# A change to a kernel

A Trainium2 kernel in Tile. Each change is traced through the code before it is run; then its result is given, and at the end why.

## The reference

~~~python
import jax, jax.numpy as jnp
from jax import lax
import numpy as np
D_MODEL = 1024
BATCH = 1
SEQ = 2048
DEPTH = 1
CHUNK = 64
Q_BLOCK = 128
N_HEADS = 8
D_LATENT = D_MODEL // 8
V_HEAD_DIM = 64
ATTN_WIDTH = N_HEADS * V_HEAD_DIM
IDX_HEADS = 8
IDX_DIM = 64
TOPK_MAX = 256
POOL_WINDOWS = (2, 4, 8, 16)
N_POOL_GROUPS = 4
POOL_WIDTH = D_MODEL // 2
POOL_GROUP = POOL_WIDTH // N_POOL_GROUPS
ROPE_THETA = 500000.0
ROPE_FRACTION = 4
D_FF = 11 * D_MODEL // 4
CONV_WIDTH = 3
LN_EPS = 1e-5
ALPHA = (2.0 * DEPTH) ** 0.25
BETA = (8.0 * DEPTH) ** -0.25
PROJ_SIZES = (N_HEADS * D_LATENT,
              D_LATENT,
              IDX_HEADS * IDX_DIM,
              IDX_HEADS,
              IDX_DIM,
              POOL_WIDTH,
              2 * D_MODEL)
PROJ_WIDTH = sum(PROJ_SIZES)
PROJ_SPLITS = tuple(int(v) for v in np.cumsum(PROJ_SIZES)[:-1])
kernel_name = "hybrid_sparse_pool_convffn_deepnorm"
def layer_norm(x, g, b):
    xf = x.astype(jnp.float32)
    mu = jnp.mean(xf, axis=-1, keepdims=True)
    var = jnp.mean(jnp.square(xf - mu), axis=-1, keepdims=True)
    return ((xf - mu) * lax.rsqrt(var + LN_EPS)).astype(x.dtype) * g + b
def rope_cos_sin(positions, dim):
    half = dim // ROPE_FRACTION // 2
    inv_freq = ROPE_THETA ** (-jnp.arange(half, dtype=jnp.float32) / half)
    ang = positions.astype(jnp.float32)[..., None] * inv_freq
    return jnp.cos(ang), jnp.sin(ang)
def apply_partial_rope(x, cos, sin):
    half = cos.shape[-1]
    r = 2 * half
    if x.ndim == 4:
        cos, sin = cos[:, :, None, :], sin[:, :, None, :]
    cos, sin = cos.astype(x.dtype), sin.astype(x.dtype)
    x1, x2 = x[..., :half], x[..., half:r]
    return jnp.concatenate([x1 * cos - x2 * sin, x2 * cos + x1 * sin, x[..., r:]], axis=-1)
def sparse_indexed_attention(q, k_lat, v_lat, q_idx, w_idx, k_idx):
    B, S, H, DL = q.shape
    topk = min(TOPK_MAX, S // 4)
    n_blocks = S // Q_BLOCK
    key_chunk = jnp.arange(S) // CHUNK
    attn_scale = DL ** -0.5
    idx_scale = IDX_DIM ** -0.5
    head_w_scale = IDX_HEADS ** -0.5
    gather = jax.vmap(lambda table, ids: table[ids])
    def one_block(blk):
        start = blk * Q_BLOCK
        qb = lax.dynamic_slice_in_dim(q, start, Q_BLOCK, axis=1)
        qib = lax.dynamic_slice_in_dim(q_idx, start, Q_BLOCK, axis=1)
        wib = lax.dynamic_slice_in_dim(w_idx, start, Q_BLOCK, axis=1)
        q_chunk = (start + jnp.arange(Q_BLOCK)) // CHUNK
        admissible = key_chunk[None, :] <= q_chunk[:, None]
        rel = jax.nn.relu(jnp.einsum('bqhd,bsd->bqhs', qib, k_idx).astype(jnp.float32) * idx_scale)
        idx_score = jnp.einsum('bqh,bqhs->bqs', wib.astype(jnp.float32) * head_w_scale, rel)
        idx_score = jnp.where(admissible[None], idx_score, -jnp.inf)
        _, sel = lax.top_k(idx_score, topk)
        valid = (sel // CHUNK) <= q_chunk[None, :, None]
        k_sel = gather(k_lat, sel)
        v_sel = gather(v_lat, sel)
        s = jnp.einsum('bqhd,bqkd->bqhk', qb, k_sel).astype(jnp.float32) * attn_scale
        s = jnp.where(valid[:, :, None, :], s, -jnp.inf)
        p = jax.nn.softmax(s, axis=-1).astype(v_sel.dtype)
        return jnp.einsum('bqhk,bqkd->bqhd', p, v_sel)
    out = lax.map(one_block, jnp.arange(n_blocks))
    return jnp.transpose(out, (1, 0, 2, 3, 4)).reshape(B, S, H, DL)
def multiscale_pool(u, w_pool, pool_scale):
    B, S, _ = u.shape
    cs = jnp.cumsum(u.astype(jnp.float32), axis=1)
    t = jnp.arange(S)
    means = []
    for g, w in enumerate(POOL_WINDOWS):
        csg = cs[..., g * POOL_GROUP:(g + 1) * POOL_GROUP]
        lagged = jnp.pad(csg, ((0, 0), (w, 0), (0, 0)))[:, :S]
        count = jnp.minimum(t + 1, w).astype(jnp.float32)[None, :, None]
        means.append((csg - lagged) / count)
    pooled = jnp.concatenate(means, axis=-1).astype(u.dtype) - u
    grouped = pooled.reshape(B, S, N_POOL_GROUPS, POOL_GROUP)
    mixed = jnp.einsum('bsgc,gcd->bsgd', grouped, w_pool).reshape(B, S, POOL_WIDTH)
    return mixed * pool_scale
def conv_ffn(x, conv_w, conv_b, w_up, w_down):
    h = x @ w_up
    h = lax.conv_general_dilated(h, conv_w[:, None, :], window_strides=(1,),
                                 padding=[(CONV_WIDTH - 1, 0)],
                                 dimension_numbers=('NWC', 'WIO', 'NWC'),
                                 feature_group_count=2 * D_FF) + conv_b
    gate, val = jnp.split(h, 2, axis=-1)
    return (jax.nn.silu(gate) * val) @ w_down
def setup_inputs(seed: int = 0) -> dict:
    key = jax.random.key(seed)
    ks = jax.random.split(key, 18)
    def nrm(k, shape, scale):
        return jax.random.normal(k, shape, jnp.float32) * scale
    x = nrm(ks[0], (BATCH, SEQ, D_MODEL), 1.0)
    offsets = jax.random.randint(ks[1], (BATCH, 1), 0, 4096, dtype=jnp.int32)
    positions = (offsets + jnp.arange(SEQ, dtype=jnp.int32)[None, :]).astype(jnp.int32)
    return {
        "x": x,
        "positions": positions,
        "w_in": nrm(ks[2], (DEPTH, D_MODEL, PROJ_WIDTH), D_MODEL ** -0.5),
        "w_uv": nrm(ks[3], (DEPTH, N_HEADS, D_LATENT, V_HEAD_DIM), D_LATENT ** -0.5),
        "w_attn_branch": nrm(ks[4], (DEPTH, ATTN_WIDTH, D_MODEL), ATTN_WIDTH ** -0.5),
        "w_pool": nrm(ks[5], (DEPTH, N_POOL_GROUPS, POOL_GROUP, POOL_GROUP), POOL_GROUP ** -0.5),
        "pool_scale": 1.0 + nrm(ks[6], (DEPTH, POOL_WIDTH), 0.1),
        "w_pool_branch": nrm(ks[7], (DEPTH, POOL_WIDTH, D_MODEL), POOL_WIDTH ** -0.5),
        "w_out": nrm(ks[8], (DEPTH, D_MODEL, D_MODEL), BETA * D_MODEL ** -0.5),
        "ln1_g": 1.0 + nrm(ks[9], (DEPTH, D_MODEL), 0.02),
        "ln1_b": nrm(ks[10], (DEPTH, D_MODEL), 0.02),
        "conv_w": nrm(ks[11], (DEPTH, CONV_WIDTH, 2 * D_FF), CONV_WIDTH ** -0.5),
        "conv_b": nrm(ks[12], (DEPTH, 2 * D_FF), 0.01),
        "w_ffn_up": nrm(ks[13], (DEPTH, D_MODEL, 2 * D_FF), D_MODEL ** -0.5),
        "w_ffn_down": nrm(ks[14], (DEPTH, D_FF, D_MODEL), BETA * D_FF ** -0.5),
        "ln2_g": 1.0 + nrm(ks[15], (DEPTH, D_MODEL), 0.02),
        "ln2_b": nrm(ks[16], (DEPTH, D_MODEL), 0.02),
    }
def reference(x, positions, w_in, w_uv, w_attn_branch, w_pool, pool_scale, w_pool_branch,
              w_out, ln1_g, ln1_b, conv_w, conv_b, w_ffn_up, w_ffn_down, ln2_g, ln2_b):
    B, S, _ = x.shape
    cos_q, sin_q = rope_cos_sin(positions, D_LATENT)
    cos_i, sin_i = rope_cos_sin(positions, IDX_DIM)
    for l in range(DEPTH):
        proj = x @ w_in[l]
        q, c_kv, q_idx, w_idx, k_idx, pool_in, gate_logits = jnp.split(proj, PROJ_SPLITS, axis=-1)
        q = apply_partial_rope(q.reshape(B, S, N_HEADS, D_LATENT), cos_q, sin_q)
        k_lat = apply_partial_rope(c_kv, cos_q, sin_q)
        q_idx = apply_partial_rope(q_idx.reshape(B, S, IDX_HEADS, IDX_DIM), cos_i, sin_i)
        k_idx = apply_partial_rope(k_idx, cos_i, sin_i)
        attn = sparse_indexed_attention(q, k_lat, c_kv, q_idx, w_idx, k_idx)
        attn = jnp.einsum('bshd,hde->bshe', attn, w_uv[l]).reshape(B, S, ATTN_WIDTH)
        branch_a = attn @ w_attn_branch[l]
        branch_b = multiscale_pool(pool_in, w_pool[l], pool_scale[l]) @ w_pool_branch[l]
        gate_a, gate_b = jnp.split(jax.nn.sigmoid(gate_logits), 2, axis=-1)
        mixed = (gate_a * branch_a + gate_b * branch_b) @ w_out[l]
        x = layer_norm(ALPHA * x + mixed, ln1_g[l], ln1_b[l])
        ffn = conv_ffn(x, conv_w[l], conv_b[l], w_ffn_up[l], w_ffn_down[l])
        x = layer_norm(ALPHA * x + ffn, ln2_g[l], ln2_b[l])
    return x
_drawn_inputs = setup_inputs
def setup_inputs(seed=0):
    import zlib
    import numpy as np
    out = dict(_drawn_inputs(seed))
    spreads = {}
    factors = {'ln1_g': 2.723, 'ln1_b': 2.801, 'conv_b': 8.0, 'ln2_g': 2.865, 'ln2_b': 2.858}
    for name, (base, spread) in spreads.items():
        noise = np.random.default_rng([zlib.crc32(name.encode()), seed]).standard_normal(out[name].shape)
        drawn = base * np.exp(spread * noise) if base else spread * noise
        out[name] = __import__('jax').numpy.asarray(drawn.astype(out[name].dtype))
    for name, factor in factors.items():
        out[name] = (out[name] * factor).astype(out[name].dtype)
    return out
~~~

## The kernel

This version passes the check below. Parts that the changes do not touch are left out, as marked.

~~~python
import heapq
import math
from contextlib import ExitStack
import concourse.bass as bass
import concourse.tile as tile
from concourse import mybir
from concourse.masks import make_identity
from concourse._compat import with_exitstack
F32 = mybir.dt.float32
F32R = mybir.dt.float32r
BF16 = mybir.dt.bfloat16
F16 = mybir.dt.float16
I32 = mybir.dt.int32
AF = mybir.ActivationFunctionType
OP = mybir.AluOpType
PSUM = bass.MemoryType.PSUM
S, D = 2048, 1024
P = 128
NB = S // P
G = 512
NG = S // G
RB = G // P
# ... lines 23 to 29 left out
DFF = 2816
NF = DFF // P
# ... lines 32 to 35 left out
ROT = 16
# ... lines 37 to 59 left out
NSTEP = 7
STEP = 2.72
PERIOD = NSTEP * STEP
# ... lines 63 to 133 left out
class Weights:
# ... lines 135 to 158 left out
    def keep(self, i):
        self.kept[i] = []
        for pair, ap in zip(self.parts[i], self.specs[i]):
            dst = [self.k.DT(list(ap.shape), name="wp") for _ in pair]
# ... lines 163 to 179 left out
    def get(self, i, ahead=3):
        self.split(i)
        for j in range(1, ahead + 1):
            self.load(i + j)
        self.split(i + 1)
        if self.period and i < self.period and self.period < len(self.specs):
            self.keep(i)
        return self.parts.pop(i)
class Kern:
    def __init__(self, ctx, tc, a, out):
# ... lines 190 to 202 left out
        self.pre = self.rowpool.enter_context(tc.tile_pool(name="pre", bufs=8))
# ... lines 204 to 228 left out
    def PS2(self, shape=(P, 1024)):
# ... lines 230 to 237 left out
        return self.rows8.tile(shape, dt, tag="rows", name=self._name("i"))
# ... lines 239 to 251 left out
    def PS3(self, shape=(P, 2, 512)):
# ... lines 253 to 274 left out
    def mm3(self, ps, ah, al, bh, bl, first, last, onto=False):
# ... lines 276 to 279 left out
    def store(self, dst, src):
        self.stores.append((dst, src))
    def after(self, n, f):
# ... lines 283 to 289 left out
    def when(self, time, f):
# ... lines 291 to 418 left out
        self.d_x1 = [self.DT([P, D], name="x1") for _ in range(NB)]
# ... lines 420 to 470 left out
    def proj_t(self, ps, w, pairs=range(DC // 2)):
# ... lines 472 to 478 left out
    def proj_r(self, ps, w, rb, n, pairs=range(DC // 2)):
# ... lines 480 to 506 left out
    def proj_index(self, g, done):
        nc = self.nc
        if g < 2:
            rows = [self.pre.tile([P, 704], F32, tag="pre", name=self._name("pre")) for _ in range(RB)]
        else:
            rows = [self.T([P, 704]) for _ in range(RB)]
        self.rows[g] = rows
# ... lines 514 to 557 left out
    def finish_index(self, g):
        nc = self.nc
        rows = self.rows.pop(g)
        krs, kds = self.M([P, RB, DL]), self.M([P, RB, 2, ID])
        for rb in range(RB):
# ... lines 563 to 583 left out
        for rb in range(RB):
# ... lines 585 to 595 left out
    def proj_q(self, g):
        nc = self.nc
        base = g * self.nab + 4
        bs = slice(g * RB, (g + 1) * RB)
        for c in range(4):
            w = self.ab.get(base + c)
            rows = self.T([P, RB, 256])
            def rotate(c=c, rows=rows):
                v = rows.rearrange("p b (h d) -> p b h d", d=DL)
                cs, sn = (t[:, bs, None, :].to_broadcast([P, RB, 2, ROT]) for t in (self.cos, self.sin))
# ... lines 606 to 619 left out
    def store_q(self):
        g, c, rows = self.qpend.pop(0)
        for i in range(2):
# ... lines 623 to 625 left out
            def copy(i=i, ps=ps):
# ... lines 627 to 630 left out
    def proj_pool(self, g):
        nc = self.nc
        base = g * self.nab
# ... lines 634 to 655 left out
    def window(self, g, k, u, win):
        nc = self.nc
        st = {"cur": u, "s": 1}
# ... lines 659 to 661 left out
        def add():
            cur, s = st["cur"], st["s"]
            nxt = self.T([P, HALO + G])
            lo = HALO - (win - 2 * s)
            nc.gpsimd.tensor_tensor(nxt[:, lo:], cur[:, lo:], cur[:, lo - s:HALO + G - s], op=OP.add)
            st["cur"], st["s"] = nxt, 2 * s
# ... lines 668 to 670 left out
        def less():
            cur = st["cur"]
            p = st["p"] = self.M([P, G])
            nc.vector.scalar_tensor_tensor(p, cur[:, HALO:], 1.0 / win, u[:, HALO:], op0=OP.mult, op1=OP.subtract)
            if g == 0:
                t = self.sml([P, HALO], tag="head")
                nc.gpsimd.tensor_tensor(t[:, :win], cur[:, HALO:HALO + win], self.rcount[:, :win], op=OP.mult)
                nc.gpsimd.tensor_tensor(p[:, :win], t[:, :win], u[:, HALO:HALO + win], op=OP.subtract)
            self.when(max(self.clocks.dve, self.clocks.pool if g == 0 else 0), high)
        def high():
            t = st["t"] = self.T([P, 2, G], F32R)
            nc.scalar.activation(t[:, 0], st["p"], AF.Copy)
            self.when(self.clocks.act, low)
        def low():
            t = self.pooled[k] = st["t"]
            nc.vector.tensor_tensor(t[:, 1], st["p"], t[:, 0].bitcast(F32), op=OP.subtract)
# ... lines 687 to 690 left out
    def pool_map(self, k):
# ... lines 692 to 695 left out
        ps = self.PS1()
# ... lines 697 to 699 left out
        self.evict(("act", lambda: nc.scalar.activation(o[:, 0], ps, AF.Identity, scale=sc)),
                   ("dve", lambda: nc.vector.scalar_tensor_tensor(
                       o[:, 1], ps, sc, o[:, 0].bitcast(F32), op0=OP.mult, op1=OP.subtract)))
        self.pm.append(o)
    def proj_gates(self, g):
        nc = self.nc
        base = g * self.nab + 8
        self.pm = []
        for j in range(4):
            while self.lazy:
                self.lazy_step()
            for i in range(2):
                w = self.ab.get(base + 2 * j + i)
# ... lines 713 to 716 left out
                def gate(dst=self.d_gm[g][:, 2 * j + i, 0], ps=ps):
                    ga = self.M([P, G])
                    nc.scalar.activation(ga, ps, AF.Sigmoid)
                    nc.scalar.dma_start(dst, ga)
# ... lines 721 to 725 left out
        base += DC
        for j in range(4):
# ... lines 728 to 737 left out
            for i in range(2):
                w = self.ab.get(base + 3 * j + i)
                ps = self.PS1()
                yield from self.proj_t(ps, w)
                def gate(ps=ps, gates=gates):
                    gb = self.M([P, G])
                    nc.scalar.activation(gb, ps, AF.Sigmoid)
                    gates.append(gb)
# ... lines 746 to 751 left out
            (wh, wl), = self.ab.get(base + 3 * j + 2)
            for i in range(2):
# ... lines 754 to 760 left out
                def branch(i=i, j=j, ps=ps, gates=gates):
                    nc.vector.tensor_tensor(gates[i], ps, gates[i], op=OP.mult)
                    self.store(self.d_gm[g][:, 2 * j + i, 1], gates[i])
# ... lines 764 to 770 left out
    def queries(self, b):
# ... lines 772 to 776 left out
        nc.vector.tensor_copy(qd, row.rearrange("p (h d) -> p h d", d=ID)[:, :, None, :]
                              .to_broadcast([P, IH, 2, ID]))
# ... lines 779 to 781 left out
        ps = self.PS2([P, IH, P])
# ... lines 783 to 791 left out
        nc.vector.tensor_tensor(lo, ps, hi.bitcast(F32), op=OP.subtract)
# ... lines 793 to 795 left out
    def index_scores(self, g):
# ... lines 797 to 799 left out
        def piece(row, wsc, h, lo, hi):
            nch = 1 if hi - lo <= 512 else 2
            cw = (hi - lo) // nch
            ps = self.PS2([P, 2, 512])
# ... lines 804 to 807 left out
            def relu():
                rl = self.T([P, nch, cw])
                nc.scalar.activation(rl, ps[:, :nch, :cw], AF.Relu, scale=ID ** -0.5)
                held[0] = self.clocks.act
                self.when(self.clocks.act, lambda: add(rl.rearrange("p c w -> p (c w)")))
            def add(rl):
                if h == 0:
                    nc.vector.tensor_scalar(row[:, lo:hi], rl, wsc, None, op0=OP.mult)
                else:
                    nc.vector.scalar_tensor_tensor(row[:, lo:hi], rl, wsc, row[:, lo:hi], op0=OP.mult, op1=OP.add)
                left[0] -= 1
# ... lines 819 to 821 left out
            self.when(self.clocks.pe + 0.25, relu)
# ... lines 823 to 855 left out
    def select(self, blocks):
# ... lines 857 to 863 left out
        def count(k, i, c):
# ... lines 865 to 867 left out
            if k:
                nc.scalar.activation(out, x, AF.Sign, bias=f, scale=-1.0, accum_out=c[:, i:i + 1])
# ... lines 870 to 909 left out
        def signs():
            for bit in range(31, -1, -1):
                for k in range(1, len(sets)):
# ... lines 913 to 918 left out
                    self.when(self.clocks.act, lambda k=k, bit=bit: settle(k, bit))
# ... lines 920 to 934 left out
        for k, half in enumerate((sets[0], [b for one in sets[1:] for b in one])):
# ... lines 936 to 941 left out
            for i, b in enumerate(half):
# ... lines 943 to 947 left out
            t0, tn, st = (self.sml([P, 4], tag=x)[:, :nh] for x in ("t0", "tn", "st"))
            nc.vector.tensor_scalar(fx, cg, TOPK - 0.5, None, op0=OP.is_gt)
            nc.vector.scalar_tensor_tensor(ab, f, -1.0, f, op0=OP.mult, op1=OP.max)
            nc.vector.scalar_tensor_tensor(st, ab, ULP, fx, op0=OP.mult, op1=OP.mult)
            nc.vector.tensor_tensor(t0, f, st, op=OP.add)
# ... lines 953 to 958 left out
            def sign(i):
                N = P * (half[i] + 1)
                sg = self.T([P, N], F16)
                nc.scalar.activation(sg, self.I[half[i]], AF.Sign, bias=tn[:, i:i + 1])
                signed.append((sg, self.clocks.act))
            sign(0)
            for i, b in enumerate(half):
# ... lines 966 to 975 left out
                nc.vector.scalar_tensor_tensor(nd, cu[:, N - 1:N], fx[:, i:i + 1], cg[:, i:i + 1],
                                               op0=OP.mult, op1=OP.subtract)
                nc.vector.tensor_scalar(nd, nd, float(TOPK), None, op0=OP.add)
                nc.vector.tensor_scalar(eq, cu, nd, None, op0=OP.is_gt)
                nc.vector.tensor_tensor(sg, sg, eq, op=OP.subtract)
                m = self.T([P, N], BF16)
                nc.vector.tensor_scalar(m, sg, -0.25, MASKED, op0=OP.is_lt, op1=OP.mult)
                self.store(self.d_msk[b], m)
# ... lines 984 to 1009 left out
        g, rb = divmod(b, RB)
# ... lines 1011 to 1024 left out
    def scores(self, b, hf):
# ... lines 1026 to 1031 left out
        elif b + 1 < NB:
# ... lines 1033 to 1038 left out
        st = self.unit[(b, hf)] = {"p": [], "sum": self.sml([P, 4, 2], tag="ssum", bufs=10), "np": npc}
        cost = 12.0 * N * 0.00042
        for h4 in range(4):
# ... lines 1042 to 1045 left out
            for pc in range(npc):
                n = min(1024, N - pc * 1024)
                ps = self.PS2()
# ... lines 1049 to 1053 left out
                nc.vector.tensor_tensor_reduce(s, ps[:, :n], m[:, pc * 1024:pc * 1024 + n], scale=1.0, scalar=-3e38,
# ... lines 1055 to 1062 left out
            for pc, (s, n) in enumerate(ps_):
                nc.scalar.activation(s, s, AF.Exp, bias=mx[:, 0:1], scale=SCALE, accum_out=st["sum"][:, h4, pc:pc + 1])
            st["p"].append([s for s, _ in ps_])
            yield 1.0 / (4 * npc)
        r = self.sml([P, 4], tag="rinv", bufs=10)
        if npc == 2:
            nc.vector.tensor_tensor(r, st["sum"][:, :, 0], st["sum"][:, :, 1], op=OP.add)
            nc.vector.reciprocal(r, r)
        else:
            nc.vector.reciprocal(r, st["sum"][:, :, 0])
        st["r"] = r
    def values(self, b, hf):
        nc = self.nc
        st = self.unit.pop((b, hf))
        acc = []
        def av(kb, pt):
            if kb == 0:
                acc.append(self.PS1())
            self.mm3(acc[0], self.vh[kb // 8][:, kb % 8], self.vl[kb // 8][:, kb % 8], pt[:, 0], pt[:, 1],
                     kb == 0, kb == b)
            if kb == b:
# ... lines 1084 to 1087 left out
                rs.append(st["r"])
                o = self.T([P, 4, P])
                nc.scalar.activation(o.rearrange("p h q -> p (h q)"), acc[0], AF.Copy)
                self.split(oh[:, :, i], ol[:, :, i], o, pool=PB <= b < NB - 1)
                if i == 1:
                    r = self.M([P, 2, 4, VD])
                    for n, v in enumerate(rs):
                        nc.gpsimd.tensor_copy(r[:, n], v.unsqueeze(2).to_broadcast([P, 4, VD]))
                    self.tails.append([TLAG, lambda: tail(oh, ol, r)])
        def tail(oh, ol, r):
# ... lines 1098 to 1111 left out
            self.store(self.d_at[g][:, 2 * hf:2 * hf + 2, rb * P:(rb + 2) * P], at.rearrange("p j i q -> p j (i q)"))
        for kb in range(b + 1):
            ps = self.PS1([P, 4, P])
            for h4 in range(4):
                p = st["p"][h4][kb // 8]
# ... lines 1117 to 1152 left out
    def scores_to(self, target):
        while not self.sdone and self.spos < target - 1e-6:
            step = next(self.schain, None)
# ... lines 1156 to 1159 left out
    def attention(self):
        tpos = 0
        sums = self.combine_w()
        for u, (b, hf) in enumerate(self.units):
# ... lines 1164 to 1167 left out
            for _ in self.values(b, hf):
                tpos += 1
                self.ahead(tpos)
                if tpos > 24 and tpos % 4 == 0:
                    next(sums, None)
# ... lines 1173 to 1175 left out
    def load_norm(self, g, b):
        t = []
        for n in (g, b):
            v = self.T([P, D])
# ... lines 1180 to 1182 left out
    def moments(self, y):
        nc = self.nc
        st = self.sml([P, 2, nc.vector.BN_STATS_DIM], tag="bn")
        for i in range(2):
            nc.vector.bn_stats(st[:, i], y[:, i * 512:(i + 1) * 512])
        mv = self.sml([P, nc.vector.BN_AGGR_DIM], tag="mv")
        nc.vector.bn_aggr(mv, st)
        return mv
    def layer_norm(self, y, gb):
# ... lines 1192 to 1196 left out
        nc.vector.scalar_tensor_tensor(y, y, mv[:, 0:1], gb[0], op0=OP.subtract, op1=OP.mult)
        nc.vector.scalar_tensor_tensor(y, y, r, gb[1], op0=OP.mult, op1=OP.add)
# ... lines 1199 to 1205 left out
    def mix_load(self, w, k, pool):
        t = self.T([P, D])
# ... lines 1208 to 1217 left out
    def transpose_x1(self, b, y):
        ps = self.PS3([P, DC, P]) if self.p3 else self.PS2([P, DC, P])
# ... lines 1220 to 1223 left out
        rb = b % RB
        self.nc.scalar.dma_start(self.d_x1T[b // 8][:, b // RB % 2, :, rb * P:(rb + 1) * P], t)
        self.nc.scalar.dma_start(self.d_x1[b], y)
    def combine_x(self, hf):
# ... lines 1228 to 1236 left out
        for k in range(4):
            u, v = nxt
            b11, b12, b21, b22 = u[:, 0], u[:, 1], v[:, 0], v[:, 1]
            nc.vector.tensor_tensor(b11, b12, b11, op=OP.subtract)
# ... lines 1241 to 1243 left out
            nc.vector.tensor_tensor(b12, b22, b12, op=OP.subtract)
            yield
            nc.vector.tensor_tensor(b22, b22, b11, op=OP.subtract)
            yield
            nc.vector.tensor_tensor(b21, b21, b22, op=OP.subtract)
            self.store(self.d_c[hf][:, 0:2, k], u)
            self.store(self.d_c[hf][:, 2:4, k], v)
            yield
    def combine_w(self):
        nc = self.nc
        w = self.a["w_ffn_down"][0]
        for j in range(NF // 2):
            b11, b12, b21, b22 = t = [self.M([P, 512]) for _ in range(4)]
            nc.sync.dma_start(self.d_wd[j], w[2 * j * P:2 * (j + 1) * P].rearrange("(a p) c -> a p c", p=P))
            for i, o in enumerate(t):
# ... lines 1259 to 1262 left out
            nc.gpsimd.tensor_tensor(b11, b12, b11, op=OP.subtract)
            nc.gpsimd.tensor_tensor(b12, b22, b12, op=OP.subtract)
            yield
            nc.gpsimd.tensor_tensor(b22, b22, b11, op=OP.subtract)
            nc.gpsimd.tensor_tensor(b21, b21, b22, op=OP.subtract)
            yield
            for i, o in enumerate(t):
                self.store(self.d_wt[j][:, i], o)
            yield
    def mix_out(self):
# ... lines 1273 to 1279 left out
        def load_gm(n):
            if n < NG * DC:
                gm = [self.M([P, G]) for _ in range(2)]
                for i, t in enumerate(gm):
# ... lines 1284 to 1289 left out
        for g in range(NG):
            at = [self.split_new(t) for t in nxt]
            mixed = []
            for dc in range(DC):
# ... lines 1294 to 1296 left out
                cs = slice(dc * P, (dc + 1) * P)
                for k in range(4):
                    wh, wl = self.wab[k]
                    self.mm3(ps, wh[:, cs], wl[:, cs], at[k // 2][0][:, k % 2], at[k // 2][1][:, k % 2],
# ... lines 1301 to 1310 left out
            if g == 0:
                gb = self.load_norm("ln1_g", "ln1_b")
            ys = []
            for rb in range(RB):
                y = self.T([P, D])
                b = g * RB + rb
                nc.sync.dma_start(y, self.a["x"][0, b * P:(b + 1) * P, :])
                ys.append(y)
# ... lines 1319 to 1328 left out
            for rb, c in order:
                r = slice(rb * P, (rb + 1) * P)
                cs = slice(c * 512, (c + 1) * 512)
# ... lines 1332 to 1336 left out
                nc.vector.scalar_tensor_tensor(ys[rb][:, cs], ys[rb][:, cs], ALPHA, ps, op0=OP.mult, op1=OP.add)
                if c:
                    b = g * RB + rb
                    self.layer_norm(ys[rb], gb)
                    self.after(5 if rb > 1 and g + 1 == NG else 3 if rb + 1 < RB else 4, lambda b=b, y=ys[rb]: self.transpose_x1(b, y))
# ... lines 1342 to 1346 left out
    def up_load(self, q):
        if q >= 2 * NF or q in self.uraw:
            return
        j, part = divmod(q % NF, 2)
# ... lines 1351 to 1373 left out
    def up_lo(self, q, name):
        w = self.uparts[q, name]
        self.nc.gpsimd.tensor_tensor(w[1], self.up_block(q, name), w[0].bitcast(F32), op=OP.subtract)
# ... lines 1377 to 1384 left out
    def x_split(self, hf, p):
        nc = self.nc
        out = self.xs[hf, p] = []
        for lo in self.xraw1.pop((hf, p)):
            hi = self.T([P, 2, G], F32R)
            nc.scalar.activation(hi, lo.bitcast(F32), AF.Copy)
            nc.vector.tensor_tensor(lo, lo.bitcast(F32), hi.bitcast(F32), op=OP.subtract)
            out.append((hi, lo))
    def ffn_ahead(self):
        nc = self.nc
        rows = self.M([2 * NF, 4, P])
        nc.sync.dma_start(rows[:, :3], self.a["conv_w"][0].rearrange("t (n p) -> n t p", p=P))
        nc.sync.dma_start(rows[:, 3], self.a["conv_b"].rearrange("o (n p) -> (o n) p", p=P))
        for n in range(8):
            self.emit((n - 7) * 5.44)
            yield
            if n == 0:
                self.cw = self.C([P, 4, 2 * NF], name="cw")
                ps = self.PS1([P, 4, P])
                for t in range(4):
                    nc.tensor.transpose(ps[:, t, :2 * NF], rows[:, t], self.ident[:2 * NF, :2 * NF])
                nc.vector.tensor_copy(self.cw, ps[:, :, :2 * NF])
    def at(self, time, f, *args):
        self.plan.append((time, len(self.plan), f, args))
    def emit(self, until):
        while self.plan and self.plan[0][0] < until:
            _, _, f, args = self.plan.pop(0)
            f(*args)
    def norm_stages(self, y, gb, act, dst):
        nc = self.nc
        mu, v, r, t = (self.sml([P, 1], tag=x, bufs=6) for x in ("nm", "nv", "nr", "nt"))
        if act != "dve":
            s, q = (self.sml([P, 1], tag=x) for x in ("ls", "lq"))
            junk = self.M([P, D], BF16)
            nc.scalar.activation(junk, y, AF.Copy, accum_out=s)
            nc.vector.tensor_scalar(mu, s, -1.0 / D, None, op0=OP.mult)
            yield
            junk = self.M([P, D], BF16)
            nc.scalar.activation(junk, y, AF.Square, bias=mu, accum_out=q)
            nc.vector.tensor_scalar(v, q, 1.0 / D, EPS, op0=OP.mult, op1=OP.add)
        else:
            mv = self.moments(y)
            nc.vector.tensor_scalar(v, mv[:, 1:2], EPS, None, op0=OP.add)
# ... lines 1428 to 1449 stand in the diff
                self.emit((n + 1) * STEP - 0.001)
                yield STEP
            self.emit(1e9)
        for _ in range(3):
            yield 0
        self.last_rows()
    def plan_ffn(self):
        self.ab, self.quads, self.u2, self.u3 = {}, {}, {}, {}
        self.hl = self.C([P, 2 * NF, 2], name="hl")
        self.he = self.C([P, 2 * NF, 2], name="he")
        half = NF * PERIOD + DSTEPS * STEP
        for hf in range(2):
            self.plan_up(hf, hf * half)
            self.plan_down(hf, hf * half + NF * PERIOD)
        self.plan.sort()
    def plan_up(self, hf, base):
        at = self.at
        lo = {"A11": -5.4, "S2": -2.8, "S3": -1.5, "S1": -0.2, "A12": 2.4, "A22": 3.7, "S4": 5.0}
        hi = {"A11": -7.5, "S2": -5.3, "S1": -4.6, "S3": -2.7, "A12": 0.1, "A22": 0.6, "S4": 3.4}
        for r in range(NF):
            q = hf * NF + r
            t = base + r * PERIOD
            if q == 0:
                at(-42, self.up_load, 0)
            at(max(t - 27, base - 20 if hf == 0 else t - 27), self.up_load, q)
            for when, *args in ((-8.0, "S1", "A21", "A22", OP.add), (-6.7, "S2", "S1", "A11", OP.subtract),
                                (-4.1, "S3", "A11", "A21", OP.subtract), (1.1, "S4", "A12", "S2", OP.subtract)):
                at(t + when, self.up_sum, q, *args)
            for name in hi:
                at(t + hi[name], self.up_hi, q, name)
                at(t + lo[name], self.up_lo, q, name)
            for p in range(NSTEP):
                at(t + p * STEP, self.up_product, q, p)
            for p, when in ((0, 1.0), (1, 2.0), (2, 3.15), (3, 4.0), (5, 6.0), (6, 7.18)):
                at(t + when * STEP + 0.01, self.up_post, q, p)
            for i, when in ((1, 17.0), (0, 20.2)):
                at(t + when, self.conv_first, q, i)
            for i, when in ((1, 18.2), (0, 21.5)):
                at(t + when, self.conv_second, q, i)
            for i, when in ((1, 20.2), (0, 22.8)):
                at(t + when, self.conv_third, q, i)
            for i, when in ((1, 22.4), (0, 24.2)):
                at(t + when, self.silu, q, i)
            if q % 2:
                for i, when in ((1, 25.2), (0, 26.4)):
                    at(t + when, self.gated, q, i)
                for n, when in ((0, 27.8), (1, 31.2)):
                    at(t + when, self.hidden_sums, q, n)
                    at(t + when + 2.8, self.hidden_store, q, n)
# ... lines 1499 to 1505 stand in the diff
        if hf == 0:
# ... lines 1507 to 1513 stand in the diff
            new = self.PS3 if q % 2 != hf else self.PS2
            self.quads[q] = [new([P, 2, 512]) for _ in range(2)]
        f0, f1 = self.quads[q]
        dst = (f0[:, 0], f1[:, 1], f1[:, 0], f0[:, 1], f0[:, 0], f1[:, 0], f0[:, 1])[p]
        w = self.uparts.pop((q, ("A11", "S2", "S3", "S1", "A12", "A22", "S4")[p]))
        made = self.made[q, p] = []
        for k in range(4):
            xh, xl = self.xs[hf, p][k // 2]
            made += self.mm3(dst, w[0][:, k], w[1][:, k], xh[:, k % 2], xl[:, k % 2], p < 4 and k == 0, k == 3, p > 3)
    def up_post(self, q, p):
        nc = self.nc
        f0, f1 = self.quads[q]
        if p == 0:
            u2 = self.u2[q] = self.M([P, 512])
            nc.scalar.activation(u2, f0[:, 0], AF.Copy)
            return
        u2 = self.u2[q]
        if p == 1:
            self.apart(nc.vector.tensor_tensor(u2, f1[:, 1], u2, op=OP.add), q, 2)
        elif p == 2:
            u3 = self.u3[q] = self.M([P, 512])
            nc.vector.tensor_tensor(u3, f1[:, 0], u2, op=OP.add)
        elif p == 3:
            self.apart(nc.vector.tensor_tensor(f1[:, 1], f0[:, 1], self.u3[q], op=OP.add), q, 4)
        else:
            dst = f1[:, 0] if p == 5 else f0[:, 1]
            nc.vector.tensor_tensor(dst, dst, u2, op=OP.add)
    def apart(self, sum, q, p):
        for m in self.made.pop((q, p)):
            self.tc.declare_no_dep(sum.ins, m.ins, reason="other banks of the tile")
    def conv_of(self, q, i):
        hf, r = divmod(q, NF)
        n = r % 2 * NF + r // 2 * 2 + i
        return hf, n, self.quads[q][i].rearrange("p q r -> p (q r)")
    def conv_first(self, q, i):
        nc, cw = self.nc, self.cw
        hf, n, v = self.conv_of(q, i)
        a = self.ab[q, i] = self.L([P, 1024])
        nc.scalar.activation(a, v, AF.Identity, bias=cw[:, 3, n:n + 1], scale=cw[:, 2, n:n + 1])
        if hf == 0:
            nc.scalar.activation(self.hl[:, n], v[:, 1022:1024], AF.Copy)
        else:
            for c in range(2):
                nc.scalar.activation(a[:, c:c + 1], a[:, c:c + 1], AF.Identity, bias=self.he[:, n, c:c + 1])
    def conv_second(self, q, i):
        hf, n, v = self.conv_of(q, i)
# ... lines 1560 to 1563 left out
        hf, n, v = self.conv_of(q, i)
# ... lines 1565 to 1568 left out
    def silu(self, q, i):
# ... lines 1570 to 1574 left out
        for c in range(2):
            nc.scalar.activation(g[:, c:c + 1], a[:, c:c + 1], AF.Copy, scale=g[:, c:c + 1])
    def gated(self, q, i):
        hf, n, v = self.conv_of(q, i)
# ... lines 1579 to 1582 left out
    def hidden_sums(self, q, n):
        nc = self.nc
        (a11, a21), (a12, a22) = ((g[:, :512], g[:, 512:]) for g in self.hidden)
        if n == 0:
            s1, s2 = self.hsum = [self.M([P, 512]) for _ in range(2)]
            nc.vector.tensor_tensor(s1, a21, a22, op=OP.add)
            nc.vector.tensor_tensor(a21, a11, a21, op=OP.subtract)
        else:
            s1, s2 = self.hsum
            s4 = self.M([P, 512])
            self.hsum.append(s4)
            nc.vector.tensor_tensor(s2, s1, a11, op=OP.subtract)
            nc.vector.tensor_tensor(s4, a12, s2, op=OP.subtract)
    def hidden_store(self, q, n):
        hf, j = q // NF, q % NF // 2
        store = self.nc.sync.dma_start
        store(self.d_h[hf][2 * j + n].rearrange("p a r -> p (a r)"), self.hidden[n])
        if n:
            for i, t in enumerate(self.hsum):
                store(self.d_hs[hf][j][:, i], t)
    def halos(self):
        nc, hl, he, cw = self.nc, self.hl, self.he, self.cw
        t = self.sml([P, 2 * NF], tag="he", bufs=1)
        nc.vector.tensor_tensor(he[:, :, 0], hl[:, :, 1], cw[:, 1], op=OP.mult)
        nc.vector.tensor_tensor(t, hl[:, :, 0], cw[:, 0], op=OP.mult)
        nc.vector.tensor_tensor(he[:, :, 0], he[:, :, 0], t, op=OP.add)
        nc.vector.tensor_tensor(he[:, :, 1], hl[:, :, 1], cw[:, 0], op=OP.mult)
    def plan_down(self, hf, base):
        at, J = self.at, NF // 2
        D = J * STEP
# ... lines 1613 to 1649 stand in the diff
        for n, rp in enumerate((0, 2, 1)):
            t = base + 6 * D + n * J * part
# ... lines 1652 to 1661 stand in the diff
    def plan_norm(self, t, b, act):
        def stage():
            if b not in self.norming:
# ... lines 1665 to 1678 stand in the diff
        self.dparts[hf, s] = h, w
    def down_hi(self, hf, s, of):
        t = self.dparts[hf, s][of]
# ... lines 1682 to 1694 stand in the diff
        for rp in rps:
            r = slice(rp * P, (rp + 1) * P)
            self.mm3(m[rp // 2][:, rp % 2], h[:, 0, r], h[:, 1, r], w[:, 0], w[:, 1],
                     j == 0 and k not in onto, j == NF // 2 - 1, k in onto)
    def down_rows(self, hf, n):
        for rb in range(4 * n, 4 * n + 4):
            y = self.ys[rb] = self.L([P, D])
# ... lines 1702 to 1748 stand in the diff
        nc.vector.tensor_scalar(v, mv[:, 1:2], EPS, None, op0=OP.add)
        nc.gpsimd.tensor_tensor(r, v, self.mhalf, op=OP.pow)
        for c in cs:
            nc.vector.scalar_tensor_tensor(y[:, c], y[:, c], mv[:, 0:1], gb[0][:, c], op0=OP.subtract, op1=OP.mult)
        nc.vector.scalar_tensor_tensor(t, r, v, r, op0=OP.mult, op1=OP.mult)
        nc.vector.tensor_scalar(t, t, -0.5, 1.5, op0=OP.mult, op1=OP.add)
        nc.vector.tensor_tensor(r, r, t, op=OP.mult)
        b = 8 + rb
        for c in cs:
            nc.vector.scalar_tensor_tensor(y[:, c], y[:, c], r, gb[1][:, c], op0=OP.mult, op1=OP.add)
            nc.sync.dma_start(self.out[0, b * P:(b + 1) * P, c], y[:, c])
    def scores_and_selection(self, groups):
        for g in groups:
            while self.keyed < g:
                yield WAIT
            yield from self.index_scores(g)
        blocks = [b for g in groups for b in range(g * RB, (g + 1) * RB) if b >= 2]
        yield from self.select(blocks)
    def run(self):
        self.qpend, self.rows, self.wi_parts, self.keyed, self.selected = [], {}, [], -1, 1
# ... lines 1769 to 1774 left out
        self.hidden, self.acc, self.ys, self.du, self.norming, self.normed = [None, None], {}, {}, {}, {}, {}
# ... lines 1776 to 1791 left out
        for g in range(NG):
            self.run_to_end(self.proj_index(g, done))
            while self.spill:
                self.store(*self.spill.pop(0))
            done = self.finish_index(g)
        self.load_parts(0, range(NFIRST, DC // 2))
        with self.tc.manual_schedule():
            for g in range(NG):
                self.clocks.shared = g == 0
                for i, step in enumerate(self.proj_pool(g)):
# ... lines 1802 to 1821 left out
def kernel(**inputs):
# ... lines 1823 to 1833 left out
    out = nc.dram_tensor("out_0_dram", (1, S, D), F32, kind="ExternalOutput").ap()
# ... lines 1835 to 1838 left out
~~~

## The check

Each version is built for the chip and then run in the instruction-level simulator with its race detector on. The run must end, and the outputs must be finite and agree with the reference within bounds. A version can fail by a data race, a semaphore race, a deadlock, NaN or inf, wrong values, a read of memory that it has not written, or a refusal by the build. The simulator fills memory that was never written with NaN and refuses most reads of bytes that still belong to an earlier tile. Tile gives a tile its slot at its first write; tiles of one tag take their slots in the order in which the code first writes them, while other ready work may be reordered; a deadlock over slots is found when the kernel is built.

## Change 1, to the kernel above

~~~diff
--- before.py
+++ after.py
@@ -1428,22 +1428,12 @@
             nc.vector.tensor_scalar(mu, mv[:, 0:1], -1.0, None, op0=OP.mult)
         nc.gpsimd.tensor_tensor(r, v, self.mhalf, op=OP.pow)
         yield
-        if act != "spread":
-            nc.vector.scalar_tensor_tensor(y, y, mu, gb[0], op0=OP.add, op1=OP.mult)
+        nc.vector.scalar_tensor_tensor(y, y, mu, gb[0], op0=OP.add, op1=OP.mult)
         nc.vector.scalar_tensor_tensor(t, r, v, r, op0=OP.mult, op1=OP.mult)
         nc.vector.tensor_scalar(t, t, -0.5, 1.5, op0=OP.mult, op1=OP.add)
         nc.vector.tensor_tensor(r, r, t, op=OP.mult)
-        if act == "spread":
-            nc.vector.tensor_tensor(mu, mu, r, op=OP.mult)
-            nc.scalar.activation(y, y, AF.Identity, bias=mu, scale=r)
-            yield
-            nc.vector.tensor_tensor(y, y, gb[0], op=OP.mult)
-            yield
-            nc.gpsimd.tensor_tensor(y, y, gb[1], op=OP.add)
-            self.store(dst, y)
-            return
         nc.vector.scalar_tensor_tensor(y, y, r, gb[1], op0=OP.mult, op1=OP.add)
-        self.store(dst, y)
+        nc.gpsimd.dma_start(dst, y)
     def ffn(self):
         with self.tc.manual_schedule():
             for n in range(2 * (NF * NSTEP + DSTEPS) + 8):
@@ -1499,7 +1489,7 @@
         if hf == 0:
             rows = ((-38, -24), (-21, -14), (-18, -9), (-16, -4), (-0.6, 6.5), (-0.4, 9), (-0.2, 11.5))
         else:
-            rows = ((-130, -118), (-110, -98), (-90, -78), (-70, -58), (-50, -38), (-11, 0.8), (-0.2, 9.5))
+            rows = ((-180, -166), (-86, -74), (-70, -58), (-54, -42), (-150, -136), (-11, 0.8), (-120, -108))
         for p, (a, b) in enumerate(rows):
             at(base + a, self.x_load, hf, p)
             at(base + b, self.x_split, hf, p)
@@ -1507,7 +1497,7 @@
             at(base + NF * PERIOD + 40, self.halos)
             self.combining = self.combine_x(1)
             for n in range(18):
-                at(base + NF * PERIOD + 12 + 2.72 * n, next, self.combining)
+                at(base + NF * PERIOD + 14 + 5.6 * n, next, self.combining)
     def up_product(self, q, p):
         hf = q // NF
         if p == 0:
@@ -1613,37 +1603,32 @@
         for s in range(DSTEPS):
             need = base + s * STEP
             t = need - (24.0 * max(0, s - J) / (6 * J) if hf else 0)
-            at(t - 13.6, self.down_load, hf, s)
-            at(t - 7.0, self.down_hi, hf, s, 1)
-            at(t - 6.3, self.down_hi, hf, s, 0)
-            at(t - 6.2, self.down_lo, hf, s, 1)
-            at(t - 5.5, self.down_lo, hf, s, 0)
+            at(max(t - 18.0, base - 14.0) + (0.01 * s if s < 8 else 0), self.down_load, hf, s)
+            for n, of in enumerate((1, 0)):
+                at(t - 7.8 + 0.7 * n, self.down_hi, hf, s, of)
+                at(t - 7.0 + 0.7 * n, self.down_lo, hf, s, of)
             if hf == 0 or s < 6 * J:
                 at(need, self.down_product, hf, s, range(4))
+        at(base + D - 12, self.down_rows, hf, 0)
+        at(base + 2 * D - 12, self.down_rows, hf, 1)
         for rp in range(4):
-            at(base + D + 0.2 + rp * 1.2, self.down_post, hf, 1, rp)
-            at(base + 2 * D + 0.2 + rp * 2.3, self.down_post, hf, 2, rp)
-            for n in range(3):
-                at(base + 3 * D + 0.2 + rp * 6.5 + n * 2.2, self.down_post, hf, (3, 8, 9)[n], rp)
-            at(base + 4 * D + 0.2 + rp * 2.3, self.down_post, hf, 4, rp)
-            at(base + 5 * D + 0.2 + rp * 2.3, self.down_post, hf, 5, rp)
-            t = base + 6 * D + 0.2 + rp * (4.0 if hf else 1.4)
-            at(t, self.down_post, hf, 6, rp)
+            for k, after, when, gap in (("copy", 1, 0.2, 1.2), ("C11", 1, 4.2, 2.6), ("U2", 2, 0.2, 2.4),
+                                        ("U2 C2", 2, 1.4, 2.4), ("S3 T3", 3, 0.2, 2.6), ("S1 T1", 4, 0.2, 2.6),
+                                        ("U2 C12", 4, 12.2, 2.6), ("C21", 5, 0.2, 4.0 if hf else 2.6),
+                                        ("C12", 6, 0.2, 2.6)):
+                at(base + after * D + when + gap * rp, self.down_post, k, rp)
             if hf:
-                self.plan_norm(t + 0.9, 8 + 4 + rp, "spread")
+                self.plan_norm(base + 5 * D + 1.2 + rp * 4.0, 8 + 4 + rp, "act")
             else:
-                at(t + 2.8, self.down_keep, 4 + rp)
-        at(base + 2 * D - 2, self.down_rows, hf, 0)
-        at(base + 3 * D - 12, self.down_rows, hf, 1)
+                at(base + 5 * D + 6 + rp * 2.6, self.down_keep, 4 + rp)
+                t = base + 7 * D + 0.2 + rp * 1.2
+                at(t, self.down_post, "A12 B21", rp)
+                at(t + 4, self.down_keep, rp)
         if hf == 0:
-            for rp in range(4):
-                t = base + 7 * D + 0.2 + rp * 1.2
-                at(t, self.down_post, hf, 10, rp)
-                at(t + 2.8, self.down_keep, rp)
             return
         at(base + 12, self.down_norm)
         for rb in range(8):
-            t = base + 30 + 15 * rb
+            t = base + 24 + 12 * rb
             at(t - 10, self.down_fetch, rb)
             self.plan_norm(t, rb, "act")
         part = 3 * 0.2267
@@ -1652,10 +1637,10 @@
             for j in range(J):
                 at(t + j * part, self.down_product, hf, 6 * J + j, (rp,))
             t += J * part + 0.7
-            at(t, self.down_post, hf, 10, rp)
-            self.plan_norm(t + 0.9, 8 + rp, "spread" if n < 2 else "dve")
+            at(t, self.down_post, "A12 B21", rp)
+            self.plan_norm(t + 0.9, 8 + rp, "act" if n < 2 else "dve")
     def down_keep(self, rb):
-        self.nc.sync.dma_start(self.d_x1[rb], self.ys[rb])
+        self.nc.gpsimd.dma_start(self.d_x1[rb], self.ys[rb])
     def down_fetch(self, rb):
         y = self.normed[rb] = self.T([P, D])
         self.nc.sync.dma_start(y, self.d_x1[rb])
@@ -1665,14 +1650,14 @@
                 y = self.normed[b] if b < 8 else self.ys[b - 8]
                 self.norming[b] = self.norm_stages(y, self.gb, act, self.out[0, b * P:(b + 1) * P, :])
             next(self.norming[b], None)
-        for n in range({"dve": 2, "act": 3, "spread": 5}[act]):
+        for n in range({"dve": 2, "act": 3}[act]):
             self.at(t + n * 2.4, stage)
     def down_load(self, hf, s):
         k, j = divmod(s, NF // 2)
         h0, h1, hs = self.d_h[hf][2 * j], self.d_h[hf][2 * j + 1], self.d_hs[hf][j]
-        a = (h0[:, 0], hs[:, 1], h1[:, 0], h0[:, 1], hs[:, 0], h1[:, 1], hs[:, 2])[k]
+        a = (h0[:, 0], hs[:, 1], h0[:, 1], hs[:, 0], h1[:, 1], hs[:, 2], h1[:, 0])[k]
         wd, wt = self.d_wd[j], self.d_wt[j]
-        b = (wd[0, :, :512], wt[:, 3], wd[1, :, :512], wt[:, 1], wt[:, 0], wt[:, 2], wd[1, :, 512:])[k]
+        b = (wd[0, :, :512], wt[:, 3], wt[:, 1], wt[:, 0], wt[:, 2], wd[1, :, 512:], wd[1, :, :512])[k]
         h, w = self.T([P, 2, 512], F32R), self.T([P, 2, 512], F32R)
         self.nc.sync.dma_start(w[:, 1].bitcast(F32), b)
         self.nc.sync.dma_start(h[:, 1].bitcast(F32), a)
@@ -1682,13 +1667,12 @@
         self.nc.scalar.activation(t[:, 0], t[:, 1].bitcast(F32), AF.Copy)
     def down_lo(self, hf, s, of):
         t = self.dparts[hf, s][of]
-        (self.nc.vector, self.nc.gpsimd)[of].tensor_tensor(t[:, 1], t[:, 1].bitcast(F32), t[:, 0].bitcast(F32),
-                                                           op=OP.subtract)
+        self.nc.vector.tensor_tensor(t[:, 1], t[:, 1].bitcast(F32), t[:, 0].bitcast(F32), op=OP.subtract)
     def down_product(self, hf, s, rps):
         k, j = divmod(s, NF // 2)
-        onto = {2: 0, 5: 3, 6: 4}
-        if j == 0 and k not in onto:
-            new = self.PS3 if (k in (0, 4)) == (hf == 1) else self.PS2
+        onto = {4: 2, 5: 3}
+        if j == 0 and k not in onto and rps[0] == 0:
+            new = self.PS3 if (k % 2 == 0) == (hf == 1) else self.PS2
             self.acc[k] = [new([P, 2, 512]) for _ in range(2)]
         m = self.acc[onto.get(k, k)]
         h, w = self.dparts[hf, s]
@@ -1702,47 +1686,48 @@
             self.nc.sync.dma_start(y, self.d_x1[8 * hf + rb])
     def down_norm(self):
         self.gb = self.load_norm("ln2_g", "ln2_b")
-    def down_post(self, hf, k, rp):
+    def down_post(self, k, rp):
         nc = self.nc
         m = {n: t[rp // 2][:, rp % 2] for n, t in self.acc.items()}
         c1, c2 = slice(0, 512), slice(512, 1024)
+        y1, y2 = self.ys.get(rp), self.ys.get(4 + rp)
         def onto(y, x):
             nc.vector.scalar_tensor_tensor(y, y, ALPHA, x, op0=OP.mult, op1=OP.add)
-        def add(out, a, b):
-            nc.vector.tensor_tensor(out, a, b, op=OP.add)
-        if k == 1 and rp % 2 == 0:
+        def add(y, x):
+            nc.vector.tensor_tensor(y, x, y, op=OP.add)
+        if k == "copy" and rp % 2 == 0:
             self.du[rp // 2] = self.L([P, 2, 512])
         u2 = self.du[rp // 2][:, rp % 2]
-        y1, y2 = self.ys.get(rp), self.ys.get(4 + rp)
-        if k == 1:
+        if k == "copy":
             nc.scalar.activation(u2, m[0], AF.Copy)
-        elif k == 2:
-            add(u2, m[1], u2)
-        elif k == 3:
+        elif k == "C11":
             onto(y1[:, c1], m[0])
-        elif k == 8:
+        elif k == "U2":
+            add(u2, m[1])
+        elif k == "U2 C2":
+            onto(y2.rearrange("p (a c) -> p a c", a=2), u2[:, None, :].to_broadcast([P, 2, 512]))
+        elif k == "S3 T3":
+            add(y2[:, c2], m[2])
+        elif k == "S1 T1":
+            add(y2[:, c2], m[3])
+        elif k == "U2 C12":
             onto(y1[:, c2], u2)
-        elif k == 9:
-            y2 = y2.rearrange("p (a c) -> p a c", a=2)
-            onto(y2, u2[:, None, :].to_broadcast([P, 2, 512]))
-        elif k == 4:
-            add(y2[:, c2], m[3], y2[:, c2])
-        elif k == 5:
-            add(y2[:, c2], m[4], y2[:, c2])
-        elif k == 6:
-            add(y2[:, c1], m[3], y2[:, c1])
+        elif k == "C21":
+            add(y2[:, c1], m[2])
+        elif k == "C12":
+            add(y1[:, c2], m[3])
         else:
-            add(y1[:, c2], m[4], y1[:, c2])
+            add(y1[:, c1], m[6])
     def last_rows(self):
         nc, rb, gb = self.nc, 3, self.gb
-        y, ps = self.ys[rb], self.acc[4][1][:, 1]
+        y, ps = self.ys[rb], self.acc[6][1][:, 1]
         st = self.sml([P, 2, nc.vector.BN_STATS_DIM], tag="bn")
         cs = [slice(c * 512, (c + 1) * 512) for c in range(2)]
-        nc.vector.bn_stats(st[:, 0], y[:, cs[0]])
+        nc.vector.bn_stats(st[:, 1], y[:, cs[1]])
         for j in range(NF // 2):
             self.down_product(1, 6 * (NF // 2) + j, (rb,))
-        nc.vector.tensor_tensor(y[:, cs[1]], ps, y[:, cs[1]], op=OP.add)
-        nc.vector.bn_stats(st[:, 1], y[:, cs[1]])
+        nc.vector.tensor_tensor(y[:, cs[0]], ps, y[:, cs[0]], op=OP.add)
+        nc.vector.bn_stats(st[:, 0], y[:, cs[0]])
         mv = self.sml([P, nc.vector.BN_AGGR_DIM], tag="mv")
         nc.vector.bn_aggr(mv, st)
         v, r, t = (self.sml([P, 1], tag=x) for x in ("lv", "lr", "lt"))
~~~

### Trace

1. The diff, in order.
 - `norm_stages`: the "spread" branch goes, and the output leaves by `nc.gpsimd.dma_start(dst, y)`.
 - `plan_up`: new load and split times for six of the seven x operands of half 1.
 - The `combine_x` steps are respaced from `12 + 2.72 * n` to `14 + 5.6 * n`.
 - `plan_down`: `down_load` moves from `t - 13.6` to `max(t - 18.0, base - 14.0)`. The hi/lo and post times change, and `down_rows` moves to `base + D - 12` and `base + 2 * D - 12`.
 - The last products read `acc[6]`, and `down_keep` goes to the gpsimd queue.
 - `down_load`: operands of k are reordered.
 - `down_lo`: vector only.
 - `down_product`: `onto = {4: 2, 5: 3}`, PS2/PS3 chosen by parity of k, and allocation guarded by `rps[0] == 0`.
 - `down_post` and `last_rows`: keyed by name, with the column halves swapped in `last_rows`.

2. Norm branch. `act` is now "act" or "dve". Both reach the two scalar_tensor_tensor lines: (y + mu)·g, then times r plus b. The stage counts are 3 and 2. "act" yields twice, so three `next` calls finish it. "dve" yields once, so two do. This holds.

3. Operand algebra. `hidden_sums` leaves hidden[0] = (A11, S3 = A11-A21), hidden[1] = (A12, A22) and hsum = (S1, S2, S4). `combine_w` gives, in order, T1, T3, B21-T2, T2. The new pairs are:
 - k0 A11·B11
 - k1 S2·T2
 - k2 S3·T3
 - k3 S1·T1
 - k4 A22·(B21-T2) onto 2
 - k5 S4·B22 onto 3
 - k6 A12·B21 alone

 The posts follow:
 - C11 = m0 + m6.
 - U2 = m0 + m1.
 - C22 = U2 + m2 + m3, taken before the onto products.
 - C21 = U2 + (m2+m4).
 - C12 = U2 + (m3+m5).

 These are the Winograd sums. ALPHA is applied once to each quarter: y1 c1 at "C11", y1 c2 at "U2 C12", and y2 at "U2 C2". The algebra is right.

4. Post order, with D = 11·2.72 = 29.92.
 - "S3 T3" runs from 3D+0.2 to 3D+8, before k4 at 4D.
 - "S1 T1" ends near 4D+8, before k5 at 5D.
 - "C21" is planned after 5D and "C12" after 6D.

 Each partial sum is read before more is added.

5. PSUM. In half 0, k0, k2 and k6 use PS2, and k1 and k3 use PS3. acc[0] is last read near D+12 and k2 starts at 2D. acc[2] is last read near 5D+8 and k6 starts at 6D. acc[1] is last read near 2D+7.4 and k3 starts at 3D. acc[3] is last read near 6D+8, and q = 22 takes PS3 (`0 != 1`) at 7D. Half 1 swaps the pools. Its "C21" ends near 5D+12.2, before 6D. No tile must outlive the one that replaces it.

6. Does the partial k6 in half 1 allocate once? The order is rp 0, 2, 1, then 3 in `last_rows`. Only rp 0 meets `rps[0] == 0`, and for `range(4)` the first element is also 0. Each rp has its own 512-column fp32 block, one 2 KiB bank, so its start flag at j = 0 clears only that bank. The Trainium skill's PSUM page gives that zero region. `last_rows` takes `acc[6][1][:, 1]`, which is rp 3, and adds it to columns 0:512, where C11 is finished. The bn_stats of columns 512: come after "C12". Consistent.

7. x operands of half 1. The last `combine_x` step is at -209.44 + 14 + 95.2 = -100.2, relative to base. The loads by p are at -180 (p0), -150 (p4), -120 (p6), then -86, -70, -54 and -11. By the algebra p0, p4 and p6 need raw blocks, and the combined ones (p1, p2, p3, p5) load from -86 on. The body of `x_load` and the flush of `self.stores` are left out, so this gap of 14 time units cannot be closed fully.

8. Rows and L tiles. ys 0-3 load at base+18 and du comes at D+0.2. ys 4-7 load at 2D-12. That is ten tiles at peak, as in the old overlap. The pool size is left out. "C11" at D+4.2 follows the load of y1, and "U2 C2" at 2D+1.4 follows that of y2.

9. Now `down_load` against whoever writes its source. It reads `self.d_h[hf][2 * j]` and `self.d_hs[hf][j]`, which `hidden_store` writes. `emit` pops the plan in sorted time order, so the planned time fixes the code order, and dependencies follow that order. PERIOD is 19.04.
 - First trip, s = 0: max(base-18, base-14) = base-14, j = 0. q = 1 stored it hundreds of units earlier.
 - Middle trip, s = 5: base+13.6-18 = -4.4, raised by 0.05, j = 5. q = 11 stored it long before.
 - s = 9: base+24.48-18 = base+6.48, j = 9. It comes from q = 19, whose t is base-57.12. Its stores are at base-26.5 and base-23.1.
 - s = 10: k = 0, j = 10. The time is base+27.2-18 = base+9.2, and the source is `h0[:, 0]` of `d_h[hf][20]`.

10. Who writes `d_h[0][20]`? j = `q % NF // 2` = 10 and n = 0 mean q = 20 or 21, and only odd q is planned under `if q % 2`. For q = 21, t = base-19.04. The call `at(t + when + 2.8, self.hidden_store, q, n)` with when = 27.8 falls at base+11.56. The load at base+9.2 is therefore issued 2.36 units earlier. The old time was base+27.2-13.6 = base+13.6, after the store.

11. Could anything raise the s = 10 load? `max(t - 18.0, base - 14.0)` picks +9.2, and the small offset applies only for s < 8. Could the dependency tracker help? It orders a read behind writes already in the code, and here the write comes later, so it can only make the store wait for the read. In half 0 this is the first use of that DRAM tile, so its bytes were never written. Half 1 repeats it with `d_h[1][20]`.

12. Next trips. s = 11 is k = 1, j = 0, whose sums are old. s = 21 (j = 10) is at base+39.1, after the last store at base+14.96. Only the s = 10 load is early.

13. Remaining places. `down_lo` on vector is legal with SBUF operands. `down_keep` writes d_x1 from gpsimd, and `down_fetch` reads it later in code order. More T tiles are in flight; the pool size is left out.

14. Weighing. The algebra, PSUM and post order hold. The load of s = 10 precedes the store of its block on every schedule, in half 0 first. The read of unwritten `d_h[0][20]` should be met first. NaN spreading from it is the second possibility, and the unseen pool sizes and store flush rank below. The forecast is a read of memory that was never written.

Verdict before the run: it reads memory that it has not written, or goes out of bounds (chance of passing: 4 in 100).

### Result

The version produced NaN or inf.

~~~text
NonfiniteError: h119_224 has 65536 nan elements, 100%
~~~

## Trying a fix

Step 10 found it: the load of s = 10 at base+9.2 precedes the store of `d_h[hf][20]` at base+11.56. The message's 65536 elements are 128 x 512, exactly `h0[:, 0]`, and its 100% NaN means none was written; `h119_224` is likely that DRAM tile.

~~~diff
--- before.py
+++ after.py
@@ -1604,5 +1604,5 @@
             need = base + s * STEP
             t = need - (24.0 * max(0, s - J) / (6 * J) if hf else 0)
-            at(max(t - 18.0, base - 14.0) + (0.01 * s if s < 8 else 0), self.down_load, hf, s)
+            at(max(t - 18.0, base - 14.0) + (0.01 * s if s < 8 else 2.5 if s == J - 1 else 0), self.down_load, hf, s)
             for n, of in enumerate((1, 0)):
                 at(t - 7.8 + 0.7 * n, self.down_hi, hf, s, of)
~~~

The load of s = 10 moves to base+11.7 in both halves: after the store at base+11.56, before the load of s = 11 at base+11.92 and well before `down_hi` at base+19.4. Tile can then order the read behind the write. The order among the planned down loads stays, so a new slot deadlock is unlikely. The main risk is a hidden second fault, chiefly the unseen flush of the `combine_x` stores before the loads from -86. Chance of passing: 85 in 100.

The patched version passed the check.

The run confirms that moving this one load to base + 11.7, behind the store at base + 11.56, is enough for the check; the patched version was not run on a chip. The patch cures the fault and gives up 2.5 of the 4.4 units by which the change had advanced this load, in each half. The name `h119_224` stays likely, not proven.

## Why change 1 failed

The rule, from the code order and Tile's tracking: a read is tied only to writes already in the code. Where `plan.sort()` and `emit` turn planned time into code order, a load must therefore be planned after the store of its block. Before the change, `t - 13.6` gave base + 13.6 and protected it. A chip would be harmed too: the product would take whatever the DRAM held (not run).

The trace in hindsight. The forecast was right about the cause; the checker reported it as NaN, which step 14 ranked second behind "The read of unwritten `d_h[0][20]` should be met first". Steps 9 to 11 decided it, by setting base + 9.2 against base + 11.56, and they hold when recounted.

Step 7 rests on the left-out `x_load` and store flush. Steps 8 and 13 rest on left-out pool sizes. The patched version passes with those parts unchanged, which settles these doubts for the check only.

To carry over. When a planned load of a DRAM block is moved earlier in code whose order follows planned times, compare the time of each block's first load with the time of that block's store. Check the blocks that are stored late above all; their first load need not be the last load of the loop, as s = 10 shows here.
